# Layer-norm sum of squares partly moved from TensorE to GpSimd, and the final weight split of each projection stage reordered on VectorE

A Trainium2 kernel in raw Bass, reviewed for correctness before it was run.

## The reference

~~~python
import math
import jax, jax.numpy as jnp
from jax import lax
import numpy as np
D_MODEL = 2048
BATCH = 1
SEQ = 256
DEPTH = 2
DEC_BATCH = 8
DEC_SEQ = 4
PAST_LEN = 2048
PAGE_SIZE = 128
N_MIXERS = 2
N_HG = (DEPTH + 1) // 2
N_GLA = DEPTH // 2
HG_KEY = 128
HG_HEADS = D_MODEL // HG_KEY
HG_VAL = D_MODEL // HG_HEADS
HG_DIM = HG_HEADS * HG_KEY
GLA_HEADS = 4
GLA_KEY_DIM = D_MODEL // 2
GLA_VAL_DIM = D_MODEL
GLA_KEY = GLA_KEY_DIM // GLA_HEADS
GLA_VAL = GLA_VAL_DIM // GLA_HEADS
GLA_RANK = 16
GLA_GATE_NORM = 16.0
GLA_IN = 2 * GLA_KEY_DIM + 2 * GLA_VAL_DIM + GLA_RANK
D_FF = 4 * D_MODEL
CHUNK = 64
ALPHA = (2.0 * DEPTH) ** 0.25
BETA = (8.0 * DEPTH) ** -0.25
EPS = 1e-5
kernel_name = "hgrn2_gla_adaln_deepnorm_step"
def layer_norm(x, w, b):
    xf = x.astype(jnp.float32)
    mu = jnp.mean(xf, -1, keepdims=True)
    xc = xf - mu
    var = jnp.mean(xc * xc, -1, keepdims=True)
    return (xc * lax.rsqrt(var + EPS) * w.astype(jnp.float32) + b.astype(jnp.float32)).astype(x.dtype)
def head_rms_norm(o, w):
    of = o.astype(jnp.float32)
    of = of * lax.rsqrt(jnp.mean(of * of, -1, keepdims=True) + EPS)
    return (of * w.astype(jnp.float32)).astype(o.dtype)
def gated_linear_recurrence(q, k, v, log_f, s0):
    B, T, H, K = q.shape
    V = v.shape[-1]
    C = CHUNK if T % CHUNK == 0 else T
    N = T // C
    f32 = jnp.float32
    def to_chunks(a):
        return a.astype(f32).reshape(B, N, C, H, a.shape[-1]).transpose(1, 0, 3, 2, 4)
    qc, kc, vc, gc = to_chunks(q), to_chunks(k), to_chunks(v), to_chunks(log_f)
    causal = jnp.tril(jnp.ones((C, C), bool))[None, None, :, :, None]
    def step(S, inp):
        qb, kb, vb, gb = inp
        b = jnp.cumsum(gb, axis=2)
        diff = b[:, :, :, None, :] - b[:, :, None, :, :]
        decay = jnp.exp(jnp.where(causal, diff, -jnp.inf))
        att = jnp.einsum('bhtk,bhsk,bhtsk->bhts', qb, kb, decay)
        o = (jnp.einsum('bhts,bhsv->bhtv', att, vb)
             + jnp.einsum('bhtk,bhkv->bhtv', qb * jnp.exp(b), S))
        b_last = b[:, :, -1:, :]
        S_new = (jnp.exp(b_last[:, :, 0, :])[..., None] * S
                 + jnp.einsum('bhsk,bhsv->bhkv', kb * jnp.exp(b_last - b), vb))
        return S_new, o
    S, o = lax.scan(step, s0.astype(f32), (qc, kc, vc, gc))
    o = o.transpose(1, 0, 3, 2, 4).reshape(B, T, H, V)
    return o.astype(q.dtype), S.astype(s0.dtype)
def hgrn2_mixer(h, w_in, lb, norm_w, w_out, s0):
    B, T, _ = h.shape
    q, f_pre, i, g = jnp.split(h @ w_in, 4, axis=-1)
    fp = f_pre.astype(jnp.float32)
    log_f = jnp.logaddexp(jnp.log(lb), jnp.log1p(-lb) + jax.nn.log_sigmoid(fp))
    k = (1.0 - lb) * jax.nn.sigmoid(-fp)
    hd = lambda a, d: a.reshape(B, T, HG_HEADS, d)
    o, s = gated_linear_recurrence(hd(jax.nn.silu(q), HG_KEY), hd(k.astype(h.dtype), HG_KEY),
                                   hd(i, HG_VAL), hd(log_f, HG_KEY), s0)
    o = head_rms_norm(o, norm_w.reshape(HG_HEADS, HG_VAL)).reshape(B, T, HG_DIM) * jax.nn.silu(g)
    return o @ w_out, s
def gla_mixer(h, w_in, w_gk2, b_gk, norm_w, w_out, s0):
    B, T, _ = h.shape
    q, k, v, g, gk_low = jnp.split(
        h @ w_in, np.cumsum([GLA_KEY_DIM, GLA_KEY_DIM, GLA_VAL_DIM, GLA_VAL_DIM]).tolist(), axis=-1)
    log_f = jax.nn.log_sigmoid((gk_low @ w_gk2 + b_gk).astype(jnp.float32)) / GLA_GATE_NORM
    hd = lambda a, d: a.reshape(B, T, GLA_HEADS, d)
    o, s = gated_linear_recurrence(hd(q * GLA_KEY ** -0.5, GLA_KEY), hd(k, GLA_KEY),
                                   hd(v, GLA_VAL), hd(log_f, GLA_KEY), s0)
    o = head_rms_norm(o, norm_w.reshape(GLA_HEADS, GLA_VAL)).reshape(B, T, GLA_VAL_DIM) * jax.nn.silu(g)
    return o @ w_out, s
def trunk(x, c, s_hg, s_gla, w_ada, b_ada, ln_w, ln_b, hg_w_in, hg_lb, hg_norm_w, hg_w_out,
          gla_w_in, gla_w_gk2, gla_b_gk, gla_norm_w, gla_w_out, w_up, w_down):
    new_hg, new_gla = [], []
    cs = jax.nn.silu(c)
    for l in range(DEPTH):
        mod = (cs @ w_ada[l] + b_ada[l])[:, None, :]
        sh1, sc1, g1, sh2, sc2, g2 = jnp.split(mod, 6, axis=-1)
        h = x * (1.0 + sc1) + sh1
        j = l // N_MIXERS
        if l % N_MIXERS == 0:
            y, s = hgrn2_mixer(h, hg_w_in[j], hg_lb[j], hg_norm_w[j], hg_w_out[j], s_hg[j])
            new_hg.append(s)
        else:
            y, s = gla_mixer(h, gla_w_in[j], gla_w_gk2[j], gla_b_gk[j], gla_norm_w[j], gla_w_out[j], s_gla[j])
            new_gla.append(s)
        x = layer_norm(ALPHA * x + (1.0 + g1) * y, ln_w[l, 0], ln_b[l, 0])
        h = x * (1.0 + sc2) + sh2
        y = jnp.square(jax.nn.relu(h @ w_up[l])) @ w_down[l]
        x = layer_norm(ALPHA * x + (1.0 + g2) * y, ln_w[l, 1], ln_b[l, 1])
    return x, jnp.stack(new_hg), jnp.stack(new_gla)
def setup_inputs(seed: int = 0) -> dict:
    key = jax.random.key(seed)
    ks = jax.random.split(key, 32)
    nrm = lambda k, shape, s: jax.random.normal(k, shape, jnp.float32) * s
    d_sc = D_MODEL ** -0.5
    hg_w_in = jnp.concatenate([
        nrm(ks[0], (N_HG, D_MODEL, HG_DIM), d_sc),
        nrm(ks[1], (N_HG, D_MODEL, HG_DIM), d_sc),
        nrm(ks[2], (N_HG, D_MODEL, HG_DIM), d_sc * BETA),
        nrm(ks[3], (N_HG, D_MODEL, HG_DIM), d_sc)], -1)
    gla_w_in = jnp.concatenate([
        nrm(ks[4], (N_GLA, D_MODEL, GLA_KEY_DIM), d_sc),
        nrm(ks[5], (N_GLA, D_MODEL, GLA_KEY_DIM), d_sc),
        nrm(ks[6], (N_GLA, D_MODEL, GLA_VAL_DIM), d_sc * BETA),
        nrm(ks[7], (N_GLA, D_MODEL, GLA_VAL_DIM), d_sc),
        nrm(ks[8], (N_GLA, D_MODEL, GLA_RANK), d_sc)], -1)
    return {
        "x_prompt": nrm(ks[9], (BATCH, SEQ, D_MODEL), 1.0),
        "x_sample": nrm(ks[10], (DEC_BATCH, DEC_SEQ, D_MODEL), 1.0),
        "state_hgrn": nrm(ks[11], (N_HG, DEC_BATCH, HG_HEADS, HG_KEY, HG_VAL), 0.5),
        "state_gla": nrm(ks[12], (N_GLA, DEC_BATCH, GLA_HEADS, GLA_KEY, GLA_VAL), 0.5),
        "c_prompt": nrm(ks[13], (BATCH, D_MODEL), 1.0),
        "c_sample": nrm(ks[14], (DEC_BATCH, D_MODEL), 1.0),
        "w_ada": nrm(ks[15], (DEPTH, D_MODEL, 6 * D_MODEL), d_sc * 0.5),
        "b_ada": nrm(ks[16], (DEPTH, 6 * D_MODEL), 0.02),
        "ln_w": 1.0 + nrm(ks[17], (DEPTH, 2, D_MODEL), 0.02),
        "ln_b": nrm(ks[18], (DEPTH, 2, D_MODEL), 0.02),
        "hg_w_in": hg_w_in,
        "hg_lb_raw": nrm(ks[19], (N_HG, HG_DIM), 0.5),
        "hg_norm_w": 1.0 + nrm(ks[20], (N_HG, HG_DIM), 0.02),
        "hg_w_out": nrm(ks[21], (N_HG, HG_DIM, D_MODEL), HG_DIM ** -0.5 * BETA),
        "gla_w_in": gla_w_in,
        "gla_w_gk2": nrm(ks[22], (N_GLA, GLA_RANK, GLA_KEY_DIM), GLA_RANK ** -0.5),
        "gla_b_gk": nrm(ks[23], (N_GLA, GLA_KEY_DIM), 0.1),
        "gla_norm_w": 1.0 + nrm(ks[24], (N_GLA, GLA_VAL_DIM), 0.02),
        "gla_w_out": nrm(ks[25], (N_GLA, GLA_VAL_DIM, D_MODEL), GLA_VAL_DIM ** -0.5 * BETA),
        "w_up": nrm(ks[26], (DEPTH, D_MODEL, D_FF), d_sc),
        "w_down": nrm(ks[27], (DEPTH, D_FF, D_MODEL), D_FF ** -0.5 * BETA),
    }
def reference(x_prompt, x_sample, state_hgrn, state_gla, c_prompt, c_sample, w_ada, b_ada, ln_w, ln_b,
              hg_w_in, hg_lb_raw, hg_norm_w, hg_w_out, gla_w_in, gla_w_gk2, gla_b_gk, gla_norm_w,
              gla_w_out, w_up, w_down):
    p = jax.nn.softmax(hg_lb_raw.astype(jnp.float32), axis=0)
    hg_lb = jnp.clip(jnp.cumsum(p, axis=0) - p[0], 0.0, 1.0 - 1e-6)
    weights = (w_ada, b_ada, ln_w, ln_b, hg_w_in, hg_lb, hg_norm_w, hg_w_out,
               gla_w_in, gla_w_gk2, gla_b_gk, gla_norm_w, gla_w_out, w_up, w_down)
    zero_hg = jnp.zeros((N_HG, x_prompt.shape[0], HG_HEADS, HG_KEY, HG_VAL), state_hgrn.dtype)
    zero_gla = jnp.zeros((N_GLA, x_prompt.shape[0], GLA_HEADS, GLA_KEY, GLA_VAL), state_gla.dtype)
    y_prompt, new_hgrn_prompt, new_gla_prompt = trunk(x_prompt, c_prompt, zero_hg, zero_gla, *weights)
    y_sample, new_hgrn_sample, new_gla_sample = trunk(x_sample, c_sample, state_hgrn, state_gla, *weights)
    return (y_prompt, y_sample, new_hgrn_prompt, new_gla_prompt, new_hgrn_sample, new_gla_sample)
_drawn_inputs = setup_inputs
def setup_inputs(seed=0):
    import zlib
    import numpy as np
    out = dict(_drawn_inputs(seed))
    spreads = {}
    factors = {'hg_norm_w': 8.0, 'gla_norm_w': 8.0}
    for name, (base, spread) in spreads.items():
        noise = np.random.default_rng([zlib.crc32(name.encode()), seed]).standard_normal(out[name].shape)
        drawn = base * np.exp(spread * noise) if base else spread * noise
        out[name] = __import__('jax').numpy.asarray(drawn.astype(out[name].dtype))
    for name, factor in factors.items():
        out[name] = (out[name] * factor).astype(out[name].dtype)
    return out
~~~

## The kernel before

This version passed the check below.

Parts that the change does not touch are left out, as marked.

~~~python
import numpy as np
import concourse.bass as bass
from concourse import mybir
F32 = mybir.dt.float32
F32R = mybir.dt.float32r
U8 = mybir.dt.uint8
ALU = mybir.AluOpType
ACT = mybir.ActivationFunctionType
P = 128
D = 2048
KB = D // P
TP, NB, TB = 256, 8, 4
TS = NB * TB
T = TP + TS
NSEQ = 1 + NB
DEPTH = 2
FF = 4 * D
ALPHA = (2.0 * DEPTH) ** 0.25
EPS = 1e-5
GLA_HEADS, GLA_K, GLA_V, GLA_RANK = 4, 256, 512, 16
HG_PAIRS = 8
GATE_NORM = 16.0
LB_LEAST = 2.0 ** -60
NLEVEL = 9
RING = 8
SPLIT = 4
AHEAD = 3
ADA_W = 1024
class Stage:
# ... lines 30 to 96 left out
    def evicted(self, n, at):
# ... lines 98 to 108 left out
        if kind == "w":
            return kind, st.tile(n, i)
        return kind, st.a0 + i if kind == "lead" else st.ada_tile(n, i)
HG_FIRST = [(p, t) for t in range(4) for p in range(3)] + [(3, t) for t in range(4)]
# ... lines 113 to 116 left out
HG_OPENING = (lead_tiles(0) + lead_tiles(1) + first_weights(0, 1) + lead_tiles(2, 0, 4) + first_weights(1, 2) +
# ... lines 118 to 121 left out
PAIRED = [(0, 0), (1, 0), (0, 1), (1, 1), (0, 2), (1, 2), (0, 3), (1, 3)]
MLP_LEAD = (first_weights(0, 3) + lead_tiles(0, 0, 8) + first_weights(3, 4) + lead_tiles(0, 8, 12) + first_weights(4, 5) +
            lead_tiles(0, 12) + first_weights(5, 6))
MLP_OPENING = list(MLP_LEAD)
for step in range(3, 64):
    MLP_OPENING += [("a", i) for i in range(32) if step == max(12 * (i // 8), 8)] + first_weights(step + 3, min(step + 4, 64))
HG = Stage(None, HG_PAIRS, 16, {3: 3, 4: 3, 5: 3, 6: 3, 7: 4}, "AVAV", lead=4 * KB, opening=HG_OPENING)
HGO = Stage(HG, 1, 32, {0: 4, 1: 4, 2: 6, 3: 2, 11: 4, 13: 4, 15: 4, 17: 4}, emptied_by="V" * 8)
MLP0 = Stage(HGO, 4, 64, {s: 8 for s in range(0, 48, 12)}, "A" * 8 + "V" * 8, lead=KB, opening=MLP_OPENING)
LOW_PANEL = -1
GL_FIRST = [(0, 0), (1, 0), (LOW_PANEL, 0), (0, 1), (1, 1), (LOW_PANEL, 1), (0, 2), (1, 2), (LOW_PANEL, 2),
            (LOW_PANEL, 3), (0, 3), (1, 3)] + [(p, t) for p in range(2, 6) for t in range(4)]
GL0 = Stage(MLP0, 1, len(GL_FIRST), {0: 8, 14: 8}, emptied_by="AAAAVV")
GLA = Stage(GL0, GLA_HEADS - 1, 24, emptied_by="AAAAVV", first=1)
GLO = Stage(GLA, 1, 32, emptied_by="V" * 8)
MLP1 = Stage(GLO, 4, 64, emptied_by="A" * 8 + "V" * 8, lead=KB, opening=MLP_LEAD + first_weights(6, 64))
ADA_HG, ADA_HGO, ADA_HGO2, ADA_LN0, ADA_MLP0, ADA_LOW, ADA_LN2 = 4, 12, 13, 14, 15, 19, 20
OUT_ORDER = PAIRED + [(p, t) for p in range(2, 8) for t in range(4)]
OUT_DONE = [6, 7] + [4 * p + 3 for p in range(2, 8)]
GLO_ORDER = PAIRED[:6] + [(2, t) for t in range(3)] + [(p, 3) for p in range(3)] + OUT_ORDER[12:]
GLO_DONE = [9, 10, 11] + OUT_DONE[3:]
PIECES = [(0, 2), (2, 4), (4, 8), (8, 12), (12, 16)]
A_BASE = [0, 4, 8, 13, 18, 22]
EARLY = 12
# ... lines 146 to 173 left out
def build_program(nc, A):
# ... lines 175 to 213 left out
    ln = mem.scratch([(act0, half)], [("ln.h", [P, 2, 4, T]), ("ln.ada", [P, 256])])
    mlp_b = mem.scratch([(act1, end)], [("mlp.r", [P, 2, 2, T]), ("mlp.ada", [P, 512]), ("mlp.sq", [P, KB, T]), ("mlp.ds", [P, T])])
    common = lambda m: [(f"{m}.x", [P, 2, 2, T]), (f"{m}.q", [P, 2, T]), (f"{m}.k", [P, 2, T]),
                        (f"{m}.pre", [P, 2, T]), (f"{m}.suf", [P, 2, T]), (f"{m}.qd", [P, 2, TS]),
                        (f"{m}.dec", [P, 2, NB])]
    hg = mem.scratch([(half, act1), (act1, end)], common("hg") + [
        ("hg.v", [P, 2, T]), ("hg.g", [P, 2, T]), ("hg.att", [P, 2, 3, P]), ("hg.near", [P, 2, 2, 32]), ("hg.atts", [96, 2, TS]),
        ("hg.tm", [P, 2, 4, P]), ("hg.ts", [96, 4, P], F32R), ("hg.vsm", [96, 2, NB, P], F32R), ("hg.sq", [P, 12 * TS]),
        ("hg.s0", [P, 2, NB, P]), ("hg.sp", [P, 2, P]), ("hg.ada", [P, 512]), ("hg.oh", [P, 4, T], F32R),
        ("hg.qz", [P, 2, 2, 4 * 36]), ("hg.os", [P, P]), ("hg.sel", [P, 2, NB // 2, 2, TB])])
# ... lines 224 to 233 left out
    gl_sv = mem.put("gl_sv", [P, 4, 3, TS], at=mem.start["gl_ksm"])
    hg_s3 = hg["sq"][:, :].rearrange("p (a c t) -> p a c t", a=4, c=3)
    yout = mem.scratch([(act0, act1)], [("yout.y", [P, 3, D])])["y"]
    main = nc.alloc_psum_tensor("main", [P, 4, 512], F32)
    b4, b5, b6, b7 = (nc.alloc_psum_tensor(f"bank{i}", [P, 512], F32) for i in (4, 5, 6, 7))
    sems = {}
    def S(name):
        if name not in sems:
            sems[name] = nc.alloc_semaphore(name)
# ... lines 243 to 254 left out
    c_loaded, x_loaded, masks_loaded = S("c_loaded"), S("x_loaded"), S("masks_loaded")
    boot_turned, boot_read = S("boot_turned"), S("boot_read")
    c_set, masks_set = S("c_set"), S("masks_set")
    c_exp, c_ready, lb_exp, lb_ready, lb_logs = S("c_exp"), S("c_ready"), S("lb_exp"), S("lb_ready"), S("lb_logs")
    a_float = S("a_float")
    a_sample = S("a_sample")
    a_high = S("a_high")
    a_ready = S("a_ready")
    act_high, act_ready = S("act_high"), S("act_ready")
    z_done = S("z_done")
    z_ready = S("z_ready")
    ln_sum, ln_mean, ln_centered = S("ln_sum"), S("ln_mean"), S("ln_centered")
    ln_parts, ln_parts_out = S("ln_parts"), S("ln_parts_out")
    half_done, ln_dsum, ln_delta, ln_spread = S("half_done"), S("ln_dsum"), S("ln_delta"), S("ln_spread")
    ln_squared, ln_var, ln_rstd, ln_scaled = S("ln_squared"), S("ln_var"), S("ln_rstd"), S("ln_scaled")
    y_turned, y_stored = S("y_turned"), S("y_stored")
    y_read = {"A": S("y_read_act"), "V": S("y_read_dve")}
    y_last = S("y_last")
    y_ready = S("y_ready")
    h_terms = S("h_terms")
    z_before = {HGO: 0, MLP0: 7, GLO: 6 + 8 * MLP0.iters, MLP1: 13 + 8 * MLP0.iters}
    act_base = {2: 0, 5: 8 * MLP0.iters}
    def mixer(m, loads, stores, own):
        names = ("gate_log gates_ready silu_soft silu_lin silu_exp exp_ready sums_ready "
                 "level_ready level_done level_read kd_exp kd_ready turned turned_read s_turned "
                 "s_turned_read s_split s_masked o_done o_read summed rstd_ready o_ready "
                 "att_set att_spread ps_done ps_read ps_stored ss_done ss_read or_done or_read qz_set sel_set").split() + own.split()
        return {name: S(f"{m}_{name}") for name in names} | {
            "s0_loaded": [S(f"{m}_s0_loaded{i}") for i in range(loads)],
            "s_stored": [S(f"{m}_s_stored{i}") for i in range(stores)]}
    H = mixer("hg", 2, 2, "gate_lin gate_mix gate_soft k_ready")
    G = mixer("gl", 4, 2, "oi_done oi_read squared sq_summed low_read gk_done gk_read gk2_loaded gk2_set")
# ... lines 287 to 323 left out
    def in_register(engine, *values):
        for value in values:
            if not isinstance(value, int):
                engine.compute_val(value)
    def y_bank(g):
# ... lines 329 to 432 left out
    def _(pe):
        mm, turn = nc.tensor.matmul, nc.tensor.transpose
        def gemm(st, n, g, p, t, x_hi, x_lo, blocks=(0, 1), between=None, banks=None, apart=False):
# ... lines 436 to 439 left out
            pe.wait_ge(lo_ready, st.tile(n, g) + 1)
# ... lines 441 to 618 left out
        def hg_out_head(pn, h):
# ... lines 620 to 634 left out
            mm(b7[:, TP:T], hg["os"][:, :], hg["sel"][:, h].rearrange("p q b t -> p (q b t)"), start=False, stop=True,
               skip_group_check=True).then_inc(H["o_done"], 1)
        def hg_sum(pn, h):
            pe.wait_ge(H["o_read"], 2 * pn + h + 1)
            if h == 0:
                pe.wait_ge(H["turned_read"], 2 * pn + 2)
            else:
                pe.wait_ge(H["rstd_ready"], 2 * pn + 1)
            mm(b6[:, 0:T], ones[:, :], hg["sq"][:, 0:T], start=True, stop=True).then_inc(H["summed"], 1)
        def hg_prompt_state(pn):
            pe.wait_ge(H["turned_read"], 2 * pn + 2)
# ... lines 646 to 724 left out
        def hgo_fill(first, last):
            if first == 0:
                pe.wait_ge(H["level_read"], 9 * HG_PAIRS - 1)
            for i in range(first, last):
                ada(HGO, 0, i, i % KB, (b5, b6)[i // KB], 0, i % KB == 0)
        def hgo_product(s, between=None, apart=False):
            p, t = OUT_ORDER[s]
            if s in (0, 2, 4, 6):
                pe.wait_ge(a_ready, a_at(1, t))
            gemm(HGO, 0, s, p, t, *((hg["oh"], ol) if t == 0 else (a_hi, a_lo)), between=between, apart=apart)
        def hg_out_projection():
            pn = HG_PAIRS - 1
# ... lines 737 to 763 left out
            hgo_product(31, apart=True)
        def out_projection(st, tail, event):
            for s, (p, t) in enumerate(GLO_ORDER):
                if s < 6:
                    tail(2 * s)
                if s in (0, 2, 4, 9):
                    pe.wait_ge(a_ready, a_at(event, t))
                if p == 2 and t == 0:
                    pe.wait_ge(G["o_read"], 4 * GLA_HEADS)
                gemm(st, 0, s, p, t, a_hi, a_lo, banks=(b6, b7) if p == 2 else None, between=(lambda: provisional_mean(2)) if s == 26 else lambda: [
                    tail(x) for x in ((2 * s + 1,) if s < 5 else (11, 12) if s == 5 else ())], apart=s == 31)
        def provisional_mean(i):
            pe.wait_ge(ln_sum, i + 1)
            mm(b4[:, 0:T], ones[:, :], mu[:, :], start=True, stop=True).then_inc(ln_mean, 1)
        def layer_norm(i, filler=None):
            for c in range(4):
                pe.wait_ge(ln_squared, 6 * i + (c + 1 if c < 3 else 5))
                for j in range(4 if c < 3 else 3):
                    last = mm(b5[32 * j:32 * j + 32, 0:T], ones[:, 0:32], mlp_b["sq"][:, 4 * c + j, :], start=c == 0,
                              stop=c == (3 if j < 3 else 2), skip_group_check=True, tile_position=(0, 32 * j))
            last.then_inc(ln_parts, 1)
            pe.wait_ge(ln_dsum, i + 1)
            mm(b7[:, 0:T], ones[:, :], mlp_b["ds"][:, :], start=True, stop=True).then_inc(ln_delta, 1)
            pe.wait_ge(ln_squared, 6 * i + 6)
            mm(b4[:, 0:T], ones[:, :], mlp_b["sq"][:, KB - 1, :], start=True, stop=False)
            pe.wait_ge(ln_parts_out, i + 1)
            mm(b4[:, 0:T], ones[:, :], rstd[:, :], start=False, stop=True).then_inc(ln_var, 1)
            if filler:
                filler(0, RING)
            else:
                for _ in range(16):
                    mm(b6[:, 0:P], ones[:, :], ones[:, :], start=True, stop=True)
        def first_chunk(e):
            pe.wait_ge(a_ready, A_BASE[e] + 1)
            return lambda: pe.wait_ge(a_ready, a_at(e, 0))
        def lead_ada(st, first, last):
            if first == 0:
                pe.wait_ge(mod_ready, ADA_HGO2 if st is MLP0 else ADA_LOW)
            for i in range(first, last):
                ada(st, 0, i, i, b6, 0, i == 0, kind="lead")
        def ln1_ada(first, last):
            if first == 0:
                pe.wait_ge(mod_ready, ADA_MLP0 + MLP0.iters - 1)
            for i in range(first, last):
                ada(GL0, 0, i, i, b6, 0, i == 0)
        def mlp(st, event, with_ada):
            for n in range(st.iters):
                for s in range(64):
# ... lines 812 to 817 left out
                    elif n == st.iters - 1 and s == 58:
                        between = lambda: provisional_mean(1 if st is MLP0 else 3)
                    if 32 <= s < 36:
                        for kp in (1, 2):
# ... lines 822 to 827 left out
                    if n == 0 and s == 5:
                        count = ADA_LN0 if with_ada else ADA_LN2
                        pe.wait_ge(mod_ready, count - 1)
                        ada_turn(count, [b7[:, 0:P], b7[:, P:2 * P]], mlp_b["ada"])
                    batch = (0 if s == 8 else None if s == 0 else s) if n == 0 else s
                    if with_ada and batch in st.ada:
# ... lines 834 to 964 left out
        def gl_out_block(n, v):
# ... lines 966 to 974 left out
            mm(bank[:, P:TP], gl["vt"][:, 1, v * P:(v + 1) * P], gl["att"][:, 2, :], start=False, stop=True,
               skip_group_check=True).then_inc(G["o_done"], 1)
        def gl_sum(n):
            pe.wait_ge(G["sq_summed"], n + 1)
            pe.wait_ge(G["ss_read"], 8 * n + 8)
            mm(b5[:, 0:T], ones[:, :], gl["v"][:, 0, :], start=True, stop=True).then_inc(G["summed"], 1)
        def gl_step(n, s, own, prev):
            pn = n - 1
# ... lines 983 to 1061 left out
    def _(act):
        tally = Tally(act, act_step)
        step = tally.step
        F = nc.scalar.activation
        def cast(st, n, g):
            slot, count = st.ring(n, "w", g)
            act.wait_ge(raw_loaded[slot], 16 * count)
            if not isinstance(n, int) or st.tile(n, g) >= SPLIT:
                act.wait_ge(tile_done, st.tile(n, g) - (SPLIT - 1))
            F(w_hi[:, st.split_slot(g)].rearrange("p k n -> p (k n)"), raw[:, slot, :], ACT.Copy).then_inc(hi_ready, 1)
        def panel_done(st, n, g):
            act.wait_ge(tile_done, st.tile(n, g) + 1)
# ... lines 1074 to 1151 left out
        def silu_soft(M, x, src):
            step(F(x, src, ACT.Abs))
            step(F(x, x, ACT.Exp, scale=-1.0))
            F(x, x, ACT.Ln, bias=ones[:, 0:1]).then_inc(M["silu_soft"], 1)
        def silu_exp(M, count, x):
            act.wait_ge(M["silu_lin"], count)
# ... lines 1158 to 1174 left out
        def gate_soft(M, buf, n):
            t1, t2 = buf["x"][:, 0], buf["x"][:, 1]
            step(F(t2, t1, ACT.Abs))
            step(F(t2, t2, ACT.Exp, scale=-1.0))
            F(t2, t2, ACT.Ln, bias=ones[:, 0:1]).then_inc(M["gate_log"], 1)
        def head_rstd(M, wait, src, width):
            act.wait_ge(M["summed"], wait)
# ... lines 1182 to 1185 left out
        def hg_load(n, h):
            act.dma_start(hg["s0"][:, h], hg_state[cols(2 * n + h, 1)].rearrange("h k b v -> (h k) b v")
                          ).then_inc(H["s0_loaded"][h], 16)
        def hg_ada_copy(used, count, bank=b5):
            act.wait_ge(ada_used, used)
            act.wait_ge(ada_turned, count - 1)
# ... lines 1192 to 1201 left out
        def hg_out(pn, h):
# ... lines 1203 to 1205 left out
            F(o_buf[:, cols(2 * pn + h, 1), :].rearrange("p a t -> p (a t)"), b7[:, 0:T], ACT.Copy)
            F(hg["sq"][:, 0:T], b7[:, 0:T], ACT.Square).then_inc(H["o_read"], 1)
        def hg_rstd(pn, h):
            if h == 1:
# ... lines 1210 to 1231 left out
        def hg_bounded_gate(n):
            act.wait_ge(H["gate_mix"], n + 1)
            step(F(hg["suf"][:, :, :], hg["suf"][:, :, :], ACT.Exp))
            F(hg["suf"][:, :, :], hg["suf"][:, :, :], ACT.Ln, bias=ones[:, 0:1]).then_inc(H["gate_soft"], 1)
        def hg_step(n, s, own, prev):
            pn = n - 1
# ... lines 1238 to 1263 left out
            if own:
# ... lines 1265 to 1281 left out
                if s >= 10:
                    level_exp(H, hg, n, s - 9)
        def hg_iteration(n, last_n=False):
            for s in range(16):
                cast(HG, n, s + AHEAD)
# ... lines 1287 to 1294 left out
        def hg_opening():
# ... lines 1296 to 1307 left out
            F(hg["v"][:, 0, :], b4[:, 0:T], ACT.Copy)
            F(hg["v"][:, 1, :], b5[:, 0:T], ACT.Copy).then_inc(panel_read["A"], 1)
            cast(HG, 0, 15)
            for L in range(1, 7):
# ... lines 1312 to 1336 left out
        def hgo_ada_copy(bank, used, count):
            act.wait_ge(ada_used, HGO.ada_tile(0, used))
            act.wait_ge(ada_turned, count - 1)
            F(hg["ada"][:, 0:256], bank[:, 0:256], ACT.Copy).then_inc(ada_copied, 1)
        def hg_out_projection():
            pn = HG_PAIRS - 1
            level_exp(H, hg, pn, 8)
            silu_exp(H, 2 * pn + 2, hg["g"][:, :, :])
            act.wait_ge(tile_done, HGO.w0)
            split_o(1)
            cast(HGO, 0, 3)
# ... lines 1348 to 1375 left out
        def square(i, n, first, last):
            act.wait_ge(ln_centered, 6 * i + n + 1)
            F(mlp_b["sq"][:, first:last, :], z[:, first:last, :], ACT.Square).then_inc(ln_squared, 1)
        def third_square(i, s):
            if s == 31:
# ... lines 1381 to 1394 left out
        def layer_norm(i, e, casts=None):
            square(i, 4, 14, 15)
            square(i, 5, 15, 16)
            act.wait_ge(ln_parts, i + 1)
            F(rstd[:, :], b5[:, 0:T], ACT.Copy, scale=1.0 / 32).then_inc(ln_parts_out, 1)
            act.wait_ge(ln_spread, i + 1)
            step(F(rstd[:, :], rstd[:, :], ACT.Ln, bias=eps[:, :]))
# ... lines 1402 to 1422 left out
            h_piece(i, e, 4)
        def mlp(st, e, n, with_ada, last_n=False):
            opening = isinstance(n, int) and n == 0
            for s in range(4 if opening else 0, 64):
# ... lines 1427 to 1441 left out
                if with_ada and s == 49:
                    act.wait_ge(ada_used, st.ada_tile(n, st.n_ada))
                    act.wait_ge(ada_turned, ADA_MLP0 - 1 + n)
                    F(mlp_b["ada"][:, :], b4[:, :], ACT.Copy).then_inc(ada_copied, 1)
                if last_n and s >= 32:
                    early_squares(1 if st is MLP0 else 3, s - 32)
# ... lines 1448 to 1468 left out
        def gl_step(n, s, own, prev):
# ... lines 1470 to 1498 left out
            if own:
# ... lines 1500 to 1540 left out
                elif s == 21:
                    act.wait_ge(G["s_turned"], 2 * n + 2)
                    F(gl["kt"].rearrange("p t j c -> p (t j c)"), b5[:, :], ACT.Copy).then_inc(G["turned_read"], 1)
                    F(gl["ks"].rearrange("p j c -> p (j c)"), b7[0:96, 0:256], ACT.Copy).then_inc(G["s_turned_read"], 1)
                elif s == 23:
# ... lines 1546 to 1548 left out
            if prev and s == 11:
                head_rstd(G, pn + 1, b5, GLA_V)
        def gl_iteration(n, prev, last_n=False):
            for s in range(24):
                cast(GLA, n, s + AHEAD)
# ... lines 1554 to 1564 left out
        def gl_opening():
            for g in range(6, len(GL_FIRST)):
# ... lines 1567 to 1571 left out
                elif g == 10:
                    panel_done(GL0, 0, 9)
                    F(gl["low"][:, :], b5[:, 0:T], ACT.Copy).then_inc(G["low_read"], 1)
                elif g == 11:
                    panel_done(GL0, 0, 10)
# ... lines 1577 to 1624 left out
    def _(dve):
        tally = Tally(dve, dve_step)
        step = tally.step
        V = nc.vector
        def split(st, n, g):
            slot, _ = st.ring(n, "w", g)
            dve.wait_ge(hi_ready, st.tile(n, g) + 1)
# ... lines 1632 to 1638 left out
        def sample_h(first, last):
            k = slice(first, last)
            h = seqs(ln["h"][:, first // 4 % 2, first % 4:first % 4 + last - first, TP:T])
            step(V.tensor_tensor(h, seqs(z[:, k, TP:T]), per_token(c1[:, k, 1:NSEQ]), ALU.mult))
            V.tensor_tensor(h, h, per_token(c0[:, k, 1:NSEQ]), ALU.add).then_inc(a_sample, 1)
        def mod_update(layer, block0, groups, count, src):
            dve.wait_ge(ada_turned, count)
# ... lines 1646 to 1863 left out
        def hg_step(n, s, own, prev):
# ... lines 1865 to 1883 left out
            if own:
# ... lines 1885 to 1900 left out
                if s == 13:
                    mod_update(0, 8 * n + 2 * KB - 8, 1, ADA_HG + n, [b7])
        def hg_iteration(n, last_n=False):
            for s in range(16):
                if s in (10, 11):
# ... lines 1906 to 1950 left out
        def residual(st, n, p, layer, gate, j, banks=None):
# ... lines 1952 to 1968 left out
            zk = z[:, 2 * j:2 * j + 2, TP:T]
            V.tensor_tensor(zk, zk, zs[:, :, :], ALU.add).then_inc(z_done, 1)
            dve.wait_ge(z_done, z_before[st] + 8 * n + j + 1)
        def residual_block(st, n, p, layer, gate, i, norm):
            src, kb = panel(st, p), KB - 2 + i
            at = gate * KB + kb
            V.scalar_tensor_tensor(out=z[:, kb, 0:TP], in0=src[:, i, 0:TP], scalar=mod[:, layer, at, 0:1],
                                   in1=z[:, kb, 0:TP], op0=ALU.mult, op1=ALU.add)
            last = V.tensor_tensor(seqs(zs[:, i:i + 1, :]), seqs(src[:, i:i + 1, TP:T]),
                                   per_token(mod[:, layer, at:at + 1, 1:NSEQ]), ALU.mult)
# ... lines 1979 to 1981 left out
            else:
                step(last)
            V.tensor_tensor(z[:, kb, TP:T], z[:, kb, TP:T], zs[:, i, :], ALU.add).then_inc(ln_centered, 1)
            dve.wait_ge(ln_centered, 6 * norm + 5 + i)
            last = V.tensor_tensor(mlp_b["ds"][:, :], mlp_b["ds"][:, :], z[:, kb, :], ALU.add)
            if i:
                last.then_inc(ln_dsum, 1)
            else:
                step(last)
        def last_panel(st, n, p, layer, gate, norm):
            dve.wait_ge(half_done, norm + 1)
            residual_block(st, n, p, layer, gate, 0, norm)
            dve.wait_ge(tile_done, st.tile(n, st.steps - 1) + 1)
            residual_block(st, n, p, layer, gate, 1, norm)
        def early_norm(i, e, s):
            def center(n, first, last):
                V.tensor_tensor(z[:, first:last, :], z[:, first:last, :],
                                mu[:, :].unsqueeze(1).to_broadcast([P, last - first, T]), ALU.subtract
                                ).then_inc(ln_centered, 1)
            if s == 26 and e is not None:
                layer, which = divmod(i, 2)
                w, b = lnv[:, 0, layer, which, :], lnv[:, 1, layer, which, :]
# ... lines 2004 to 2007 left out
                step(V.tensor_tensor(c0[:, :, :], sc, per_seq(b), ALU.mult))
                step(V.tensor_tensor(c0[:, :, :], c0[:, :, :], sh, ALU.add))
                V.tensor_scalar(awb[:, 0, :], w, ALPHA, None, ALU.mult)
                step(V.tensor_scalar(awb[:, 1, :], b, ALPHA, None, ALU.mult))
# ... lines 2012 to 2017 left out
            elif s == 30:
                center(2, 8, 12)
            elif s == 31:
                center(3, 12, 16)
                dve.wait_ge(ln_squared, 6 * i + 1)
                dve.wait_ge(ln_centered, 6 * i + 4)
                step(V.tensor_tensor(mlp_b["ds"][:, :], z[:, 12, :], z[:, 13, :], ALU.add))
        def out_projection(st, tail, e, layer):
            for s in range(32):
                if s == 1:
                    low_part(e, 2, o_buf[:, 8:12, :])
                for x in ((2 * s, 2 * s + 1) if s < 5 else (10,) if s == 5 else ()):
                    tail(x)
                if s >= 29:
                    early_norm(2, 5, s)
                split(st, 0, s + AHEAD)
                if s == 5:
                    for x in range(11, 18):
                        tail(x)
                if s == 5:
                    low_part(e, 3, o_buf[:, 12:16, :])
                if s and s - 1 in GLO_DONE:
                    p = GLO_DONE.index(s - 1)
                    dve.wait_ge(tile_done, st.tile(0, s - 1) + 1)
                    if p == 0:
                        if layer:
                            dve.wait_ge(z_ready, 2)
                    residual(st, 0, p, layer, 2, p, (b6, b7) if p == 2 else None)
                if s < 29:
                    early_norm(2, 5, s)
            last_panel(st, 0, 7, layer, 2, 2)
        def hg_out_projection():
            pn = HG_PAIRS - 1
            hg_read(pn, 6, True)
            level_mul(H, hg, pn, 8)
            silu_mul(H, 2 * pn + 2, hg["g"][:, :, :], panel(HG, 3), HG, pn, 3)
            hg_read(pn, 7, True)
            low_part(1, 1, o_buf[:, 4:8, :])
            split(HGO, 0, 3)
            hg_read(pn, 8, True)
            hg_key_mul(pn)
            low_part(1, 2, o_buf[:, 8:12, :])
            split(HGO, 0, 4)
            hg_spread(pn)
            hg_sample_split(pn)
            split(HGO, 0, 5)
            split(HGO, 0, 6)
            hg_scale(pn, 0)
            split(HGO, 0, 7)
            hg_scale(pn, 1)
            low_part(1, 3, o_buf[:, 12:16, :])
            split(HGO, 0, 8)
            hg_masked(pn)
            mod_update(0, 88, 1, ADA_HGO, [b7[:, 0:256]])
            for s in range(6, 32):
                if s >= 29:
                    early_norm(0, 2, s)
                split(HGO, 0, s + AHEAD)
                if s == 22:
                    mod_update(1, 0, 1, ADA_HGO2, [b7[:, 0:256]])
                if s and s - 1 in OUT_DONE:
                    p = OUT_DONE.index(s - 1)
                    dve.wait_ge(tile_done, HGO.tile(0, s - 1) + 1)
                    residual(HGO, 0, p, 0, 2, p)
                if 7 <= s <= 10:
                    hg_state(pn, s - 7, (b4, b5, b7, b4)[s - 7])
                if s < 29:
                    early_norm(0, 2, s)
            last_panel(HGO, 0, 7, 0, 2, 0)
        hg_out_projection()
        def layer_norm(i, e, splits=None):
            def shift(first, last):
                step(V.tensor_tensor(z[:, first:last, :], z[:, first:last, :],
                                     mu[:, :].unsqueeze(1).to_broadcast([P, last - first, T]), ALU.subtract))
            def scale(first, last):
                V.tensor_tensor(z[:, first:last, :], z[:, first:last, :],
                                rstd[:, :].unsqueeze(1).to_broadcast([P, last - first, T]), ALU.mult).then_inc(ln_scaled, 1)
            dve.wait_ge(ln_delta, i + 1)
            step(V.tensor_scalar(mu[:, :], b7[:, 0:T], 1.0 / D, None, ALU.mult))
            ds = mlp_b["ds"][:, :]
            step(V.tensor_tensor(ds, mu[:, :], mu[:, :], ALU.mult))
            dve.wait_ge(ln_var, i + 1)
            V.scalar_tensor_tensor(out=rstd[:, :], in0=b4[:, 0:T], scalar=1.0 / D, in1=ds, op0=ALU.mult, op1=ALU.subtract
                                   ).then_inc(ln_spread, 1)
            shift(0, 4)
            dve.wait_ge(ln_rstd, i + 1)
            if e is None:
                for c in range(4):
                    if c:
# ... lines 2107 to 2126 left out
            piece(2)
            if splits is GL0:
                split(GL0, 0, 3)
                split(GL0, 0, 4)
# ... lines 2131 to 2143 left out
            split(splits, 0, 3)
            low(2)
            piece(3)
            split(splits, 0, 4)
            shift(12, 16)
            low(3)
            piece(4)
            split(splits, 0, 5)
            split(splits, 0, 6)
            low(4)
        def mlp(st, e, n, layer, with_ada, last_n=False):
            opening = isinstance(n, int) and n == 0
            for s in range(4 if opening else 0, 64):
                if last_n and s >= 61:
                    early_norm(*((1, 3) if st is MLP0 else (3, None)), s - 32)
                if not (last_n and st is MLP1 and s + AHEAD >= 64):
                    split(st, n, s + AHEAD)
                if opening and s == 6:
                    mod_update(1, *((8, 1, ADA_LN0) if with_ada else (88, 1, ADA_LN2)), [b7])
                if s % 4 == 0 and (8 if opening else 4) <= s <= 32 or opening and s == 7:
                    p = s // 4 - 1
                    r = mlp_b["r"][:, p % 2]
                    dve.wait_ge(act_high, act_base[e] + 8 * n + p + 1)
                    step(V.tensor_tensor(r, r, r, ALU.mult))
                    V.tensor_tensor(act_lo[:, 2 * p:2 * p + 2, :], r, act_hi[:, 2 * p:2 * p + 2, :].bitcast(F32),
                                    ALU.subtract).then_inc(act_ready, 1)
                if s % 4 == 0 and s > 32:
                    if s == 36:
                        dve.wait_ge(z_ready, 1 if st is MLP0 else 3)
                    dve.wait_ge(tile_done, st.tile(n, s - 1) + 1)
                    residual(st, n, s // 4 - 1, layer, 5, s // 4 - 9)
                if with_ada and s == 54:
                    mod_update(1, 16 * n + 16, 2, ADA_MLP0 + n, [b6[:, 0:256], b6[:, 256:512]])
                if last_n and 32 <= s < 61:
                    early_norm(*((1, 3) if st is MLP0 else (3, None)), s - 32)
            if last_n:
                last_panel(st, n, 15, layer, 5, 1 if st is MLP0 else 3)
            else:
                dve.wait_ge(tile_done, st.tile(n, 63) + 1)
                residual(st, n, 15, layer, 5, 7)
        def mlp_stage(st, e, layer, with_ada, name):
            mlp(st, e, 0, layer, with_ada)
            tally.start(name)
            with dve.Fori(1, st.iters - 1) as n:
                tally.at(n, 1)
                mlp(st, e, n, layer, with_ada)
            tally.end(st.iters - 2)
            mlp(st, e, st.iters - 1, layer, with_ada, last_n=True)
        layer_norm(0, 2, MLP0)
        mlp_stage(MLP0, 2, 0, True, "mlp0_dve")
        layer_norm(1, 3, GL0)
        def gl_read(n, L, prev):
            if L == 0 and prev:
# ... lines 2197 to 2201 left out
            dve.wait_ge(G["level_done"], 9 * n + max(L + 1, 2))
            bank = b4 if L % 2 == 0 else b5
            if L <= 2:
                for q in (0, 32):
# ... lines 2206 to 2231 left out
        def gl_state(n, b):
            dve.wait_ge(G["ss_done"], 8 * n + b + 1)
            if b >= 2:
                dve.wait_ge(G["s_stored"][b % 2], 64 * n + 16 * (b // 2))
            for j, bank in enumerate((b4, b5)):
                last = V.scalar_tensor_tensor(out=gl["s1"][:, b % 2, j, :], in0=gl["s0"][:, b % 4, j, :],
                                              scalar=gl["dec"][:, j, b:b + 1], in1=bank[:, :],
# ... lines 2239 to 2256 left out
        def gl_step(n, s, own, prev):
            pn = n - 1
            if prev:
# ... lines 2260 to 2265 left out
                if s == 10:
                    dve.wait_ge(G["squared"], pn + 1)
                    step(V.tensor_tensor(gl["v"][:, 0:2, :], gl["v"][:, 0:2, :], gl["v"][:, 2:4, :], ALU.add))
                    V.tensor_tensor(gl["v"][:, 0, :], gl["v"][:, 0, :], gl["v"][:, 1, :], ALU.add).then_inc(G["sq_summed"], 1)
            if own:
                if s == 6:
# ... lines 2272 to 2303 left out
            if prev:
                if s == 13:
                    gl_rstd_mul(pn)
                elif 14 <= s <= 17:
                    gl_scale(pn, s - 14)
        def gl_iteration(n, prev, last_n=False):
            for s in range(24):
                if s in (11, 12):
# ... lines 2312 to 2350 left out
        tally.end(GLA_HEADS - 2)
        gl_iteration(GLA_HEADS - 1, True, last_n=True)
        out_projection(GLO, lambda s: gl_step(GLA_HEADS, s, False, True), 4, 1)
        layer_norm(2, 5, MLP1)
        mlp_stage(MLP1, 5, 1, False, "mlp1_dve")
        layer_norm(3, None)
        dve.wait_ge(ln_scaled, 5 * 3 + 4)
        for kb in range(12, 16):
            last = V.tensor_scalar(z[:, kb, :], z[:, kb, :], lnv[:, 0, 1, 1, kb:kb + 1], lnv[:, 1, 1, 1, kb:kb + 1],
                                   ALU.mult, ALU.add)
        last.then_inc(y_last, 1)
        for g in Y_COPIES["V"]:
            dve.wait_ge(y_turned, g + 1)
            V.tensor_copy(y_piece(g), y_bank(g)[0:P if g % 3 < 2 else TS, :]).then_inc(y_read["V"], 1)
    @block.gpsimd
    def _(pool):
        nc.gpsimd.memset(ones[:, :], 1.0)
        nc.gpsimd.memset(eps[:, :], EPS).then_inc(boot_set, 1)
        def sums(M, buf, n, steps_before):
            for L in range(1, 9):
                pool.wait_ge(M["exp_ready"], 8 * n + L)
                pre1, pre2 = (halves(buf["pre"], L, second) for second in (False, True))
                suf1 = halves(buf["suf"], L, False)
                nc.gpsimd.tensor_tensor(suf1, suf1, last_of(pre2), ALU.add).then_inc(pool_step, 1)
                pool.wait_ge(pool_step, steps_before + 8 * n + L)
                nc.gpsimd.tensor_tensor(pre2, pre2, last_of(pre1), ALU.add).then_inc(M["sums_ready"], 1)
        pool_steps = 0
        def step(instruction):
            nonlocal pool_steps
            pool_steps += 1
            instruction.then_inc(pool_step, 1)
            pool.wait_ge(pool_step, pool_steps)
        def feature_sum(i, before):
            for j in range(EARLY // 2):
                pool.wait_ge(z_done, before + j + 1)
                for kb in (2 * j, 2 * j + 1):
                    if kb == 0:
                        continue
                    first = z[:, 0, :] if kb == 1 else mu[:, :]
                    add = nc.gpsimd.tensor_tensor(mu[:, :], first, z[:, kb, :], ALU.add)
                    if kb < EARLY - 1:
                        step(add)
            add.then_inc(ln_sum, 1)
        def affine(i):
            for n, (first, last_kb) in enumerate(PIECES):
                pool.wait_ge(a_float, 4 + 5 * i + n + 1)
                pool.wait_ge(a_sample, 4 + 5 * i + n + 1)
                for kb in range(first, last_kb):
                    last = nc.gpsimd.tensor_scalar(z[:, kb, :], z[:, kb, :], awb[:, 0, kb:kb + 1], awb[:, 1, kb:kb + 1],
                                                   ALU.mult, ALU.add)
            last.then_inc(z_ready, 1)
        with pool.Fori(0, HG_PAIRS) as n:
            sums(H, hg, n, 0)
        pool_steps += 8 * HG_PAIRS
        feature_sum(0, z_before[HGO])
        affine(0)
        feature_sum(1, z_before[MLP0] + 8 * (MLP0.iters - 1))
        affine(1)
        before_gla = pool_steps
        with pool.Fori(0, GLA_HEADS) as n:
            sums(G, gl, n, before_gla)
        pool_steps += 8 * GLA_HEADS
        feature_sum(2, z_before[GLO])
        affine(2)
        feature_sum(3, z_before[MLP1] + 8 * (MLP1.iters - 1))
    block.__exit__(None, None, None)
STEPS = {"hg_act": 9, "hg_dve": 7, "gl_act": 7, "gl_dve": 5, "mlp0_dve": 8, "mlp1_dve": 8}
BOOT_LOADS = 8
Y_COPIES = {"A": [0, 1, 2, 3, 4, 5, 8, 11], "V": [6, 7, 9, 10]}
Y_STORES = [0, 1, 2, 3, 4, 6, 7, 9, 10]
class Tally:
    def __init__(self, engine, sem):
        self.engine, self.sem, self.count, self.turn = engine, sem, 0, 0
    def step(self, instruction):
        self.count += 1
        instruction.then_inc(self.sem, 1)
        self.engine.wait_ge(self.sem, self.count + self.turn)
    def start(self, name):
        self.name, self.before = name, self.count
    def at(self, n, first):
        self.turn = n * STEPS[self.name] - first * STEPS[self.name]
# ... lines 2432 to 2434 left out
INPUTS = ["x_prompt", "x_sample", "state_hgrn", "state_gla", "c_prompt", "c_sample", "w_ada", "b_ada", "ln_w", "ln_b",
          "hg_w_in", "hg_lb_raw", "hg_norm_w", "hg_w_out", "gla_w_in", "gla_w_gk2", "gla_b_gk", "gla_norm_w",
          "gla_w_out", "w_up", "w_down"]
OUTPUTS = [("y_prompt", (1, TP, D)), ("y_sample", (NB, TB, D)), ("new_hgrn_prompt", (1, 1, 16, P, P)),
# ... lines 2439 to 2449 left out
def kernel(**inputs):
# ... lines 2451 to 2456 left out
    for name, a in arrays.items():
        args[name[3:]] = nc.dram_tensor(name, a.shape, mybir.dt.from_np(a.dtype), kind="ExternalInput").ap()
    for name, shape in OUTPUTS:
        args[name] = nc.dram_tensor(f"out_{name}", shape, F32, kind="ExternalOutput").ap()
# ... lines 2461 to 2464 left out
~~~

## The change

The change shortens the critical tail before each layer norm. GpSimd, idle after the feature sum, folds squared blocks 4–11 onto blocks 0–3 in place as they become ready, so TensorE needs seven column-tiled matmuls for the partial sums instead of fifteen. VectorE defers the last look-ahead weight split of HGO, GLO and MLP0 until after `last_panel`, so the residual and its `ln_centered` and `ln_dsum` signals go out sooner. A new semaphore `ln_added` hands the folded squares from GpSimd to TensorE.

~~~diff
--- before.py
+++ after.py
@@ -266,8 +266,9 @@
     ln_sum, ln_mean, ln_centered = S("ln_sum"), S("ln_mean"), S("ln_centered")
     ln_parts, ln_parts_out = S("ln_parts"), S("ln_parts_out")
     half_done, ln_dsum, ln_delta, ln_spread = S("half_done"), S("ln_dsum"), S("ln_delta"), S("ln_spread")
     ln_squared, ln_var, ln_rstd, ln_scaled = S("ln_squared"), S("ln_var"), S("ln_rstd"), S("ln_scaled")
+    ln_added = S("ln_added")
     y_turned, y_stored = S("y_turned"), S("y_stored")
     y_read = {"A": S("y_read_act"), "V": S("y_read_dve")}
     y_last = S("y_last")
     y_ready = S("y_ready")
@@ -775,13 +776,16 @@
         def provisional_mean(i):
             pe.wait_ge(ln_sum, i + 1)
             mm(b4[:, 0:T], ones[:, :], mu[:, :], start=True, stop=True).then_inc(ln_mean, 1)
         def layer_norm(i, filler=None):
-            for c in range(4):
-                pe.wait_ge(ln_squared, 6 * i + (c + 1 if c < 3 else 5))
-                for j in range(4 if c < 3 else 3):
-                    last = mm(b5[32 * j:32 * j + 32, 0:T], ones[:, 0:32], mlp_b["sq"][:, 4 * c + j, :], start=c == 0,
-                              stop=c == (3 if j < 3 else 2), skip_group_check=True, tile_position=(0, 32 * j))
+            pe.wait_ge(ln_squared, 6 * i + 5)
+            for j in range(3):
+                mm(b5[32 * j:32 * j + 32, 0:T], ones[:, 0:32], mlp_b["sq"][:, 12 + j, :], start=True, stop=False,
+                   skip_group_check=True, tile_position=(0, 32 * j))
+            pe.wait_ge(ln_added, 2 * i + 2)
+            for j in range(4):
+                last = mm(b5[32 * j:32 * j + 32, 0:T], ones[:, 0:32], mlp_b["sq"][:, j, :], start=j == 3, stop=True,
+                          skip_group_check=True, tile_position=(0, 32 * j))
             last.then_inc(ln_parts, 1)
             pe.wait_ge(ln_dsum, i + 1)
             mm(b7[:, 0:T], ones[:, :], mlp_b["ds"][:, :], start=True, stop=True).then_inc(ln_delta, 1)
             pe.wait_ge(ln_squared, 6 * i + 6)
@@ -2029,9 +2033,10 @@
                 for x in ((2 * s, 2 * s + 1) if s < 5 else (10,) if s == 5 else ()):
                     tail(x)
                 if s >= 29:
                     early_norm(2, 5, s)
-                split(st, 0, s + AHEAD)
+                if s < 31:
+                    split(st, 0, s + AHEAD)
                 if s == 5:
                     for x in range(11, 18):
                         tail(x)
                 if s == 5:
@@ -2045,8 +2050,9 @@
                     residual(st, 0, p, layer, 2, p, (b6, b7) if p == 2 else None)
                 if s < 29:
                     early_norm(2, 5, s)
             last_panel(st, 0, 7, layer, 2, 2)
+            split(st, 0, 31 + AHEAD)
         def hg_out_projection():
             pn = HG_PAIRS - 1
             hg_read(pn, 6, True)
             level_mul(H, hg, pn, 8)
@@ -2071,9 +2077,10 @@
             mod_update(0, 88, 1, ADA_HGO, [b7[:, 0:256]])
             for s in range(6, 32):
                 if s >= 29:
                     early_norm(0, 2, s)
-                split(HGO, 0, s + AHEAD)
+                if s < 31:
+                    split(HGO, 0, s + AHEAD)
                 if s == 22:
                     mod_update(1, 0, 1, ADA_HGO2, [b7[:, 0:256]])
                 if s and s - 1 in OUT_DONE:
                     p = OUT_DONE.index(s - 1)
@@ -2083,8 +2090,9 @@
                     hg_state(pn, s - 7, (b4, b5, b7, b4)[s - 7])
                 if s < 29:
                     early_norm(0, 2, s)
             last_panel(HGO, 0, 7, 0, 2, 0)
+            split(HGO, 0, 31 + AHEAD)
         hg_out_projection()
         def layer_norm(i, e, splits=None):
             def shift(first, last):
                 step(V.tensor_tensor(z[:, first:last, :], z[:, first:last, :],
@@ -2155,9 +2163,9 @@
             opening = isinstance(n, int) and n == 0
             for s in range(4 if opening else 0, 64):
                 if last_n and s >= 61:
                     early_norm(*((1, 3) if st is MLP0 else (3, None)), s - 32)
-                if not (last_n and st is MLP1 and s + AHEAD >= 64):
+                if not (last_n and (st is MLP1 and s + AHEAD >= 64 or s == 63)):
                     split(st, n, s + AHEAD)
                 if opening and s == 6:
                     mod_update(1, *((8, 1, ADA_LN0) if with_ada else (88, 1, ADA_LN2)), [b7])
                 if s % 4 == 0 and (8 if opening else 4) <= s <= 32 or opening and s == 7:
@@ -2177,8 +2185,10 @@
                 if last_n and 32 <= s < 61:
                     early_norm(*((1, 3) if st is MLP0 else (3, None)), s - 32)
             if last_n:
                 last_panel(st, n, 15, layer, 5, 1 if st is MLP0 else 3)
+                if st is MLP0:
+                    split(st, n, 63 + AHEAD)
             else:
                 dve.wait_ge(tile_done, st.tile(n, 63) + 1)
                 residual(st, n, 15, layer, 5, 7)
         def mlp_stage(st, e, layer, with_ada, name):
@@ -2390,8 +2400,14 @@
                     add = nc.gpsimd.tensor_tensor(mu[:, :], first, z[:, kb, :], ALU.add)
                     if kb < EARLY - 1:
                         step(add)
             add.then_inc(ln_sum, 1)
+        def add_squares(i):
+            for c in (1, 2):
+                pool.wait_ge(ln_squared, 6 * i + c + 1)
+                nc.gpsimd.tensor_tensor(mlp_b["sq"][:, 0:4, :], mlp_b["sq"][:, 0:4, :], mlp_b["sq"][:, 4 * c:4 * c + 4, :], ALU.add
+                                        ).then_inc(ln_added, 1)
+                pool.wait_ge(ln_added, 2 * i + c)
         def affine(i):
             for n, (first, last_kb) in enumerate(PIECES):
                 pool.wait_ge(a_float, 4 + 5 * i + n + 1)
                 pool.wait_ge(a_sample, 4 + 5 * i + n + 1)
@@ -2402,18 +2418,22 @@
         with pool.Fori(0, HG_PAIRS) as n:
             sums(H, hg, n, 0)
         pool_steps += 8 * HG_PAIRS
         feature_sum(0, z_before[HGO])
+        add_squares(0)
         affine(0)
         feature_sum(1, z_before[MLP0] + 8 * (MLP0.iters - 1))
+        add_squares(1)
         affine(1)
         before_gla = pool_steps
         with pool.Fori(0, GLA_HEADS) as n:
             sums(G, gl, n, before_gla)
         pool_steps += 8 * GLA_HEADS
         feature_sum(2, z_before[GLO])
+        add_squares(2)
         affine(2)
         feature_sum(3, z_before[MLP1] + 8 * (MLP1.iters - 1))
+        add_squares(3)
     block.__exit__(None, None, None)
 STEPS = {"hg_act": 9, "hg_dve": 7, "gl_act": 7, "gl_dve": 5, "mlp0_dve": 8, "mlp1_dve": 8}
 BOOT_LOADS = 8
 Y_COPIES = {"A": [0, 1, 2, 3, 4, 5, 8, 11], "V": [6, 7, 9, 10]}
~~~

## The check

The check is the build for the chip, then a run in the instruction-level simulator with its race detector on. The run must end, and the outputs must be finite and agree with the reference within bounds. The ways it can end:

A. it passes
B. a data race: two accesses to the same memory (SBUF, PSUM or DRAM) that nothing orders, a PSUM bank conflict among them
C. a semaphore race: a wait that different increments can meet, or an increment or clear that is not ordered with a wait and can change what the wait sees
D. deadlock or hang: instructions wait on each other for ever, whether the build finds the cycle, the simulator stops, or the run times out
E. NaN or inf turns up in an output or on the way
F. wrong values: finite, but they differ from the reference by more than the check allows
G. a read of memory that was never written or still holds another tile's data, or an access out of bounds
H. the build refuses the kernel: no space, an operand or instruction that the hardware rules do not allow, or a check of the builder such as low-precision accumulation
I. the chip stops the program with an error

## The review, before the run

**In-place fold on GpSimd (most risk).**
- `add_squares(i)` waits `ln_squared >= 6*i + c + 1`, so 6i+2 for c=1 and 6i+3 for c=2.
- ScalarE raises `ln_squared` once per `square`. The old TensorE loop read blocks 4–7 after 6i+2 and blocks 8–11 after 6i+3, so these thresholds cover the same writes. At 6i+2, blocks 0–3 are also written.
- The second add reads what the first wrote. `pool.wait_ge(ln_added, 2 * i + c)` separates them, as the Trainium skill's GPSIMD Engine Reference requires when one Pool instruction depends on another.
- Only GpSimd raises `ln_added`, twice per norm. After norm i it stands at 2i+2, exactly TensorE's wait; over i=0..3 it ends at 8.

**Coverage of the sum.**
- Quadrants 0–2 of `b5` take `sq[12+j]` with `start=True`, then `sq[j]` with `start=False`.
- Quadrant 3 takes only `sq[3]`, with `start=j == 3` and `stop=True`.
- Blocks 0–11 are inside the folded four, 12–14 enter directly, and 15 still goes to `b4`. Every block counts once.
- All 128 partitions of `b5` are written before the ScalarE copy with scale 1/32.
- The start flag clears written-bits per bank and quadrant (the Trainium skill, PSUM page). The late start in quadrant 3 cannot disturb quadrants 0–2, and their adds are issued before it anyway.

**Later reuse of `sq`.**
- GpSimd's reads of blocks 4–11 are new. They finish before `ln_added` reaches 2i+2, which TensorE awaits before the matmul that raises `ln_parts`.
- A writer that was ordered after TensorE's old reads through `ln_parts` or later is therefore ordered after GpSimd too.
- Aliased `hg` or `gl` bytes were already overwritten by ScalarE's squares, and GpSimd comes after those.
- The first write to `b5` now waits for 6i+5 instead of 6i+1, which is only stronger.

**Deadlock through GpSimd.**
- The chain is feature sum, `ln_sum`, provisional mean, centring, `ln_squared`, fold, `ln_added`, partial sums. It does not return to GpSimd before `affine(i)`.
- `affine(i)` waits for `a_float` and `a_sample`, which follow the norm. Nothing before the fold needs `z_ready` of the same norm.

**Deferred split.**
- HGO and GLO skip s=31 and issue `split(..., 31 + AHEAD)` after `last_panel`. MLP0's last trip skips s=63 and issues 66 afterwards. MLP1 still issues nothing past 63. Each tile is split once and in order, before the norm's `split(..., 3)`.
- `last_panel` needs `half_done` and tile 31 (or 63). TensorE needs `lo_ready` only up to that tile, whose split was issued at s=28 (or 60).
- The delay reaches the weight ring. In `MLP_LEAD`, weight 2 is load 2 and lead tile 7 is load 10, which share a slot with `RING = 8`. Lead tile 7 therefore waits for the deferred split.
- Its consumer is `filler(0, RING)`, which runs after `ln_var`. The split depends only on the earlier cast and precedes VectorE's `ln_delta` wait, so no cycle forms.
- The cast cannot lie behind `last_panel` in ScalarE's order, because the old code needed it before `last_panel` and ran.
- The low half's buffer is read under TensorE's own `lo_ready` wait. `last_panel`'s signals do not stand in for it.

**Smaller points.**
- `mlp.sq` has no dtype entry, so it appears to be F32, and `[P, 4, T]` is a plain slice. All three operands are SBUF, so GpSimd touches no PSUM.
- Re-associating a sum of positive fp32 squares is harmless.
- One more semaphore likely fits: the visible names come to roughly 130, against the 256 on the core, of which some are reserved.
- The moved split in MLP0's last trip lies after `tally.end`, so loop step counts hold.

Least trust: the deferred split against the load ring, since the loader and the body of `split` are not shown.

A 90%, B 3%, C 1%, D 3%, E 0.5%, F 1.5%, G 0.5%, H 0.5%, I 0%.

Forecast: A.

## The result

The version passed the check. It also gave the right result on a Trainium2 chip.

## Which parts matter

Each of these was run through the same check:

- the change without its part at lines 779 to 2033 (from `for c in range(4):`) of the kernel before: failed with a data race ("RaceCondition: Single-core race (core 0) / READ(mlp_sq_85) without proper synchronization with prior op WRITE(mlp_sq_85) which is Pool instruction #154, but this READ is only synchronized with Pool instructions through #153. / Prior Instruction I-36624 :  PL TensorTensor wait:S[ln_squared]>=2 out=[dt.float32@mlp_sq_85_set:[[4608, 128], [1, 1152]]] in=[dt.float32@mlp_sq_85_set:[[4608, 128], [1, 1152]], dt.float32@mlp_sq_85_set+1152:[[4608, 128], [1, 1152]]] op=AluOpType.add  update:S[ln_added]++1")

## Why

The verdict is settled: the version passed the check and gave the right result on a chip. The places below could have broken it.

**The hand-over of the folded squares.** GpSimd now writes bytes that TensorE reads. `add_squares` overwrites `mlp_b["sq"][:, 0:4, :]` twice per norm, and TensorE reads those four blocks only after `pe.wait_ge(ln_added, 2 * i + 2)`. Only GpSimd raises `ln_added`, by two per norm, so the count reaches 2, 4, 6 and 8, which are TensorE's four thresholds.

The run with a part left out bears on this place. That part contains the new TensorE loop and the first `if s < 31:` guard in VectorE's `out_projection`. Without it, the old TensorE loop stayed beside GpSimd's folds.

The old loop had no wait on `ln_added`, and it read blocks 0–3 after `ln_squared` reached 6i+1. The check then reported a race on `mlp_sq_85`. The unsynchronized write is a Pool add with `wait:S[ln_squared]>=2` and operands at offsets 0 and 1152.

With T = 288, 1152 is four blocks, and the threshold 2 is 6i+c+1 for i=0, c=1. This is the first fold of norm 0. The message does not name the reader; the old loop's matmuls on blocks 0–3 fit it. Even reads ordered after the folds would have counted blocks 4–11 twice (not run).

**From ScalarE to GpSimd.** The folds wait for 6i+2 and 6i+3. The old TensorE loop used the same thresholds before it read blocks 4–7 and 8–11, and that version passed. A wait one lower would let the fold read squares still being written (not run).

**Between the two folds.** The second add reads and rewrites the first one's output. `pool.wait_ge(ln_added, 2 * i + c)` orders them.

**The sum in PSUM.** In quadrants 0–2 of `b5`, block 12+j starts the group and folded block j adds to it. Quadrant 3 has one matmul, and `start=j == 3` makes it overwrite. The start flag clears written-bits only in the bank's quadrants that its output touches, so it does not reach the other three sums.

With `start=True` for every j, blocks 12–14 would be lost. With `False` for j=3, that quadrant could add to older contents of `b5` (neither run). Block 15 still goes to `b4`, so each of the 16 blocks counts once.

**Later use of `sq`.** The folds finish before `ln_added` reaches 2i+2, and TensorE passes that wait before the matmul that raises `ln_parts`. A writer ordered after `ln_parts` is therefore also ordered after GpSimd's reads.

**The deferred split.** HGO and GLO skip s=31 and MLP0's last trip skips s=63. Each split is issued once after `last_panel`, before the norm's `split(splits, 0, 3)` or `split(GL0, 0, 3)`, so the order of tiles is kept. Tile 31 was split at s=28 and tile 63 at s=60, so `last_panel` waits for nothing that the deferred split provides. Placed after the norm's split of tile 3, it would break that order (not run).

**What the evidence does not settle.** No reported failure tests the deferred split alone. The run without a part also left `out_projection` splitting tile 34 twice, but its first failure lies in norm 0, before GLO. Nothing shown measures whether the kernel became faster.

## On a chip

A simulator pass leaves open whether the real engine timing and the real written-bits of `b5` behave as modelled when four column tiles share one bank. The chip run closed this for the run made, since the result was right. This rests on that reported result and the code; no timing or repeated runs are shown.

## The review in hindsight

The forecast of a pass was right. The deciding step was the count for `ln_added`: "After norm i it stands at 2i+2, exactly TensorE's wait". The run without the new TensorE loop failed on a read of `mlp_sq_85` not ordered with the first fold, so the review ranked the right place first.

The step "Every block counts once" closed the numerical suspicion, and the check of the quadrant start flags closed the one for PSUM.

One statement goes too far. The review says the wait between the two folds is there "as the Trainium skill's GPSIMD Engine Reference requires when one Pool instruction depends on another". That page asks for a wait when an instruction reads partitions that a different core wrote. This fold is elementwise on the same partitions, so each core reads its own. The wait still gives an explicit order, as `step` does in `feature_sum`, and the conclusion stands.

The place named least trusted, the deferred split against the load ring, did not fail. No run with a part left out isolates it.

## What to carry to other kernels

When an engine starts to modify in place a buffer that another engine reads afterwards, put the reader's wait for the modified bytes on the new writer's semaphore, and keep the old wait for bytes that the new writer does not touch, as blocks 12–15 do here. The old producer's count no longer orders the read of the modified bytes, and the run with the old TensorE loop was refused as a race. Count the new semaphore over every use, and check that each block still enters the sum once. Where matmuls of one group are reordered or removed, check again, bank by bank and quadrant by quadrant, which one starts the accumulation.
